# A change to a kernel

A Trainium2 kernel in raw Bass. Each change is traced through the code before it is run; then its result is given, and at the end why.

## The inputs

From the reference program:

~~~python
D_MODEL = 1024
BATCH = 1
SEQ = 256
DEPTH = 4
HEAD_DIM = 128
N_HEADS = D_MODEL // HEAD_DIM
N_DIFF_HEADS = D_MODEL // (2 * HEAD_DIM)
D_FF = 2816
ROPE_THETA = 500000.0
ROT_DIM = HEAD_DIM // 4
Q_BLOCK = 128
N_MIXERS = 3
EPS = 1e-6
NEG = -1e30
SB_NEG = -1e4
N_SB = (DEPTH + 2) // 3
N_DIFF = (DEPTH + 1) // 3
N_FOX = DEPTH // 3
kernel_name = "hybrid_sb_diff_fox_macaron"
F32 = jnp.float32
_drawn_inputs = setup_inputs
def setup_inputs(seed: int = 0) -> dict:
    key = jax.random.key(seed)
    ks = jax.random.split(key, 13)
    D, F = D_MODEL, D_FF
    x = jax.random.normal(ks[0], (BATCH, SEQ, D), F32)
    norm_g = 1.0 + 0.02 * jax.random.normal(ks[1], (DEPTH, 3, D), F32)
    final_g = 1.0 + 0.02 * jax.random.normal(ks[2], (D,), F32)
    ffn_w_gate = jax.random.normal(ks[3], (DEPTH, 2, D, F), F32) * D ** -0.5
    ffn_w_up = jax.random.normal(ks[4], (DEPTH, 2, D, F), F32) * D ** -0.5
    ffn_w_down = jax.random.normal(ks[5], (DEPTH, 2, F, D), F32) * F ** -0.5
    w_qkv = jax.random.normal(ks[6], (DEPTH, D, 3 * D), F32) * D ** -0.5
    w_o = jax.random.normal(ks[7], (DEPTH, D, D), F32) * D ** -0.5
    diff_lambda = 0.1 * jax.random.normal(ks[8], (N_DIFF, 4, HEAD_DIM), F32)
    diff_subln_g = 1.0 + 0.02 * jax.random.normal(ks[9], (N_DIFF, 2 * HEAD_DIM), F32)
    fox_w_f = jax.random.normal(ks[10], (N_FOX, D, N_HEADS), F32) * 0.5 * D ** -0.5
    fox_b_f = 2.0 + 0.1 * jax.random.normal(ks[11], (N_FOX, N_HEADS), F32)
    return {"x": x, "norm_g": norm_g, "final_g": final_g,
            "ffn_w_gate": ffn_w_gate, "ffn_w_up": ffn_w_up, "ffn_w_down": ffn_w_down,
            "w_qkv": w_qkv, "w_o": w_o,
            "diff_lambda": diff_lambda, "diff_subln_g": diff_subln_g,
            "fox_w_f": fox_w_f, "fox_b_f": fox_b_f}
def setup_inputs(seed=0):
    import zlib
    import numpy as np
    out = dict(_drawn_inputs(seed))
    spreads = {}
    factors = {'final_g': 7.805, 'diff_subln_g': 14.876, 'fox_b_f': 31.064, 'fox_w_f': 8.0}
    for name, (base, spread) in spreads.items():
        noise = np.random.default_rng([zlib.crc32(name.encode()), seed]).standard_normal(out[name].shape)
        drawn = base * np.exp(spread * noise) if base else spread * noise
        out[name] = __import__('jax').numpy.asarray(drawn.astype(out[name].dtype))
    for name, factor in factors.items():
        out[name] = (out[name] * factor).astype(out[name].dtype)
    return out
~~~

## The kernel

This version passes the check below. Parts that the changes do not touch are left out, as marked.

~~~python
import math
from contextlib import ExitStack
import numpy as np
import concourse.bass as bass
from concourse import mybir
F32 = mybir.dt.float32
F32R = mybir.dt.float32r
ALU = mybir.AluOpType
ACT = mybir.ActivationFunctionType
AX_X = mybir.AxisListType.X
P = 128
D, T, FF, DEPTH = 1024, 256, 2816, 4
HD = 128
DT = D // P
TB = T // P
COLS = 256
CHUNK = DT * COLS
HALF = CHUNK // 2
UNITS = FF // COLS
SEVEN = 2, 4, 7, 9
PLAIN = [s for s in range(UNITS) if s not in SEVEN and s - 1 not in SEVEN]
PAIRS = D // COLS
FFN_CHUNKS = 3 * UNITS + 3 * len(SEVEN)
ATT_CHUNKS = 4 * PAIRS
CHUNKS = DEPTH * (2 * FFN_CHUNKS + ATT_CHUNKS)
NORMS = 3 * DEPTH + 1
V_BANK = 2, 3, 2, 0
APART = 1, 2, 0, 3
BANKS = 4
HALF_D = D // 2
# ... lines 31 to 35 left out
RAW = 5
# ... lines 37 to 39 left out
EPS = 1e-6
# ... lines 41 to 43 left out
STICK, DIFF, FOX = range(3)
KINDS = [i % 3 for i in range(DEPTH)]
LAM_INIT = 0.8 - 0.6 * math.exp(-0.3 * KINDS.index(DIFF))
ROT = 32
# ... lines 48 to 51 left out
ATT_ORDER = ([("v", 0), ("v", 1), ("q", 0), ("k", 0), ("v", 2), ("v", 3), ("q", 1), ("k", 1)]
             + [x for j in range(2, PAIRS) for x in (("q", j), ("k", j), ("o", j - 2))]
             + [("o", PAIRS - 2), ("o", PAIRS - 1)])
FORMS = "t3", "t2", "t4"
PARTS = "b11", "t1", "t2", "b21", "t3", "t4", "b22"
def chained(s):
    return s in SEVEN and s - 2 in SEVEN
def pair_order(s):
# ... lines 60 to 72 stand in the diff
    order = []
    for s in range(UNITS):
        if s in SEVEN:
            order += pair_order(s)
        elif s - 1 in SEVEN:
            continue
        elif s - 2 in SEVEN:
            order += [("top", s), ("bottom", s), ("down", s - 2), ("down", s - 1)]
# ... lines 81 to 83 left out
FFN_ORDER = ffn_order()
def constants():
# ... lines 86 to 94 left out
    for at, mask in ((C_STRICT_T, strict), (C_CAUSAL, causal)):
        c[:, at:at + P] = mask
        c[:, at + 2 * P:at + 3 * P] = mask
    half = ROT // 2
    inv = np.float32(500000.0) ** (-np.arange(half, dtype=np.float32) * np.float32(2.0) / np.float32(ROT))
    ang = (np.arange(T, dtype=np.float32)[:, None] * inv[None, :].astype(np.float32)).astype(np.float64).T
    for at, f, sign in ((C_COS, np.cos, 1.0), (C_SIN, np.sin, -1.0)):
# ... lines 102 to 106 left out
    for layer in range(DEPTH):
        for part in range(3):
# ... lines 109 to 113 left out
SUMS, EXTRA = RAW, RAW + 1
def plan():
    uses, loads, users, places = [], [], [], {}
    for layer, n, c0, att, no in phases():
        order = ATT_ORDER if att else FFN_ORDER
        for w, (what, j) in enumerate(order, c0):
# ... lines 120 to 123 left out
            if (what, j) == ("b11", SEVEN[0]) and n == 0:
                loads.append(("b11", 0, 0, SEVEN[0], SUMS, None))
            if (what, j) == ("t1", SEVEN[0]) and n == 0:
                loads.append(("b22", 0, 0, SEVEN[0], EXTRA, None))
            if what == "t1":
                uses.append((what, no, j, SUMS, p + 1))
            elif what == "b22":
                uses.append((what, no, j, EXTRA, p + 1))
            elif what in FORMS:
                uses.append((what, no, j, *places[{"t2": "b11", "t3": "b12", "t4": "b21"}[what]]))
            else:
                uses.append((what, no, j, len(users) % RAW, len(users) // RAW + 1))
            for load in ("b12",) if what == "t1" else () if what in (*FORMS, "b22") else (what,):
                r = len(users)
                places[load] = r % RAW, r // RAW + 1
                loads.append((load, layer, n % 3, j, r % RAW, users[r - RAW] if r >= RAW else None))
                users.append(("form", len(FORMS) * (p + 1)) if load == "b11" else
                             ("lo", c0 + order.index(("t4", j)) + 1) if load == "b21" else
                             ("lo", c0 + order.index(("t3", j)) + 1) if load == "b12" else ("lo", w + 1))
# ... lines 143 to 153 stand in the diff
ADD_FROM = [i for i, load in enumerate(LOADS) if load[0] == "b12"]
LAST_SUM = [c for c, use in enumerate(USES) if use[0] == "t1"][-1]
def trunk(nc, stream, x_in, gains, consts, lam_in, subln_in, wf_in, bf_in, final_in, out):
    with ExitStack() as ctx:
        def sb(name, shape, dt=F32):
            return ctx.enter_context(nc.sbuf_tensor(name, shape, dt))
        def sem(name):
            return ctx.enter_context(nc.semaphore(name))
# ... lines 162 to 168 left out
        final_gain = extra[:, 0, 0:D]
# ... lines 170 to 189 left out
        sums = sb("sums", [P, 2, TB])
        mean = sb("mean", [P, TB])
        r_col = sb("r_col", [P, TB])
# ... lines 193 to 213 left out
        acc = ctx.enter_context(nc.psum_tensor("acc", [P, 4, 512], F32))
# ... lines 215 to 222 left out
        acc_ready = sem("acc_ready")
        x_updated = sem("x_updated")
        turned_psum, turned_ready = sem("turned_psum"), sem("turned_ready")
        xg_hi_ready, xg_ready = sem("xg_hi_ready"), sem("xg_ready")
        squares_ready = sem("squares_ready")
# ... lines 228 to 232 left out
        minus_ready, r_neg_ready, final_loaded = sem("minus_ready"), sem("r_neg_ready"), sem("final_loaded")
        token_sums_ready, token_hi_ready, token_lo_ready = (
            sem("token_sums_ready"), sem("token_hi_ready"), sem("token_lo_ready"))
        part_psum, part_copied, pair_sums_ready = sem("part_psum"), sem("part_copied"), sem("pair_sums_ready")
        pair_silu_ready, pair_h_ready = sem("pair_silu_ready"), sem("pair_h_ready")
# ... lines 238 to 268 left out
        last_gained_ready, last_ready = sem("last_gained_ready"), sem("last_ready")
# ... lines 270 to 280 left out
        squares = [wide_flat[:, (BANKS + i) * HALF_D:(BANKS + i + 1) * HALF_D] for i in range(2)]
        attn = work[:, 2:4, 0:TRI]
        last_gained = wide_flat[:, 0:HALF_D]
# ... lines 284 to 293 left out
        both = lambda a: a.unsqueeze(1).broadcast_to([a.shape[0], 2, a.shape[1]])
# ... lines 295 to 300 left out
        S1, S2, S3, S4 = 1, 0, 4, 2
        def token_hi(i):
            if i in (S1, S2):
                at = 0 if i == S1 else 2
                return scratch_r[:, at:at + 2, 2 * T:2 * TRI]
            at = 5 if i == S3 else 3
            return wide_r[:, at * HALF_D:(at + 1) * HALF_D]
        def token_part(i, k):
            at = 0 if i == S1 else 2 if i == S2 else 5 if i == S3 else 3
# ... lines 310 to 316 left out
        def down(w, c):
            return w[:, c % RING, :].rearrange("p (k n) -> p k n", k=2)
        def x_part(bank):
            return x[:, bank % TB, bank // TB * HALF_D:(bank // TB + 1) * HALF_D]
# ... lines 321 to 326 left out
        def banks_of(n):
            return (0, 2, 1, 3) if n == NORMS - 1 else (0, 1, 2, 3)
# ... lines 329 to 364 left out
        block = ctx.enter_context(nc.Block())
# ... lines 366 to 428 left out
        def _(act):
# ... lines 430 to 452 left out
            def split_to(c):
                while split[0] <= min(c, CHUNKS - 1):
                    hi(split[0])
                    split[0] += 1
            def ffn(layer, n, c0, _, f):
# ... lines 458 to 463 left out
                def token_sums_hi(parts):
                    for i in parts:
                        which = (S3, S1, S2, S4)[i]
                        act.wait_ge(token_sums_ready, BANKS * f + i + 1)
                        source = halves(token_sum(which)) if which in (S1, S2) else token_sum(which)
                        nc.scalar.activation(token_hi(which), source, ACT.Copy).then_inc(token_hi_ready, 1)
                def silu(s, tb):
                    act.wait_ge(gu_psum, (f * len(PLAIN) + PLAIN.index(s)) * TB + tb + 1)
                    nc.scalar.activation(hidden_source(s)[tb], unit_bank(s, tb)[:, 0:COLS], ACT.Silu,
                                         scale=r_col[:, tb:tb + 1]).then_inc(silu_ready, 1)
                def plain_step(s):
# ... lines 475 to 492 left out
                    q = c0 + FFN_ORDER.index(("b11", s + 1))
# ... lines 494 to 497 left out
                def pair_step(s):
                    p, q = f * len(SEVEN) + SEVEN.index(s), c0 + FFN_ORDER.index(("b11", s))
# ... lines 500 to 506 stand in the diff
                        act.wait_ge(part_psum, len(PARTS) * p + part_count(s, "t1"))
                        nc.scalar.activation(fifth_copy(s), work[:, 3, :], ACT.Copy).then_inc(part_copied, 1)
                    def sixth_copied():
                        act.wait_ge(part_psum, len(PARTS) * p + part_count(s, "t2"))
                        nc.scalar.activation(first_sum, work[:, chain_bank(s), :], ACT.Copy).then_inc(part_copied, 1)
                    def silu_11():
                        act.wait_ge(part_psum, len(PARTS) * p + part_count(s, "b21"))
                        nc.scalar.activation(first_part[:, 0:COLS], work[:, seed_bank(s), 0:COLS], ACT.Silu,
                                             scale=r_col[:, 0:1]).then_inc(pair_silu_ready, 1)
                    def silu_21():
                        act.wait_ge(part_psum, len(PARTS) * p + part_count(s, "t4"))
                        nc.scalar.activation(pair_h[:], work[:, chain_bank(s), 0:COLS], ACT.Silu,
                                             scale=r_col[:, 1:2]).then_inc(pair_silu_ready, 1)
                    def silu_12():
                        act.wait_ge(r_neg_ready, f + 1)
                        act.wait_ge(pair_sums_ready, 2 * p + sum_count("c12"))
                        nc.scalar.activation(first_sum[:, 0:COLS], first_sum[:, 0:COLS], ACT.Silu,
                                             scale=r_neg[:, 0:1]).then_inc(pair_silu_ready, 1)
                    def silu_22():
                        act.wait_ge(r_neg_ready, f + 1)
                        act.wait_ge(pair_sums_ready, 2 * p + sum_count("c22"))
                        place = fifth_copy(s)[:, 0:COLS]
                        nc.scalar.activation(place, place, ACT.Silu, scale=r_neg[:, 1:2]).then_inc(pair_silu_ready, 1)
# ... lines 530 to 553 left out
                    if s > SEVEN[0]:
                        split_to(q + 6)
                    sixth_copied()
                    split_to(q + 7)
# ... lines 558 to 567 stand in the diff
                    elif s in SEVEN:
                        pair_step(s)
                split_to(c0 + FFN_CHUNKS + 3)
            def attention(layer, n, c0, _, kind):
                first = layer * PAIRS
                kind = KINDS[layer]
                def values(j):
                    split_to(c0 + ATT_ORDER.index(("v", j)) + 3)
                    act.wait_ge(v_psum, first + j + 1)
                    if j == 0:
                        act.wait_ge(r_col_ready, n + 1)
                    half, tb = j // TB, j % TB
                    nc.scalar.activation(v[:, tb, half * HALF_D:(half + 1) * HALF_D], work[:, V_BANK[j], :],
                                         ACT.Identity, scale=r_col[:, tb:tb + 1]).then_inc(v_ready, 1)
# ... lines 582 to 594 left out
                if kind == FOX:
# ... lines 596 to 598 left out
                    nc.scalar.activation(fg[:, 1], fg[:, 1], ACT.Exp, scale=-1.0).then_inc(act_step, 1)
# ... lines 600 to 619 left out
                def mix(b):
# ... lines 621 to 626 left out
                    if b == first + PAIRS - 1:
# ... lines 628 to 632 left out
                        nc.scalar.activation(scratch[:, 2, 0:2 * T], work[:, 0, :], ACT.Square).then_inc(osq_ready, 1)
                        return
                    nc.scalar.activation(head_out, work[:, 0, :], ACT.Copy)
                    nc.scalar.activation(scratch[:, 2, 0:2 * T], work[:, 0, :], ACT.Square).then_inc(osq_ready, 1)
                def sub_norm(b):
                    act.wait_ge(ovar_ready, b - first + 1)
                    nc.scalar.activation(scratch[:, 2, 0:T], scratch[:, 2, 0:T], ACT.Ln).then_inc(act_step, 1)
                    own_step()
                    nc.scalar.activation(scratch[:, 2, 0:T], scratch[:, 2, 0:T], ACT.Exp, scale=-0.5).then_inc(or_ready, 1)
                def sub_norm_split(b):
                    slot = 2 * (b % 2)
                    act.wait_ge(on_ready, b - first + 1)
# ... lines 645 to 648 left out
                def exponentials(a):
                    act.wait_ge(scores_ready, a + 1)
                    if kind == STICK:
                        nc.scalar.activation(s_b, s_a, ACT.Abs).then_inc(act_step, 1)
                        own_step()
                        nc.scalar.activation(s_b, s_b, ACT.Exp, scale=-1.0).then_inc(act_step, 1)
                        own_step()
                        nc.scalar.activation(s_c, s_b, ACT.Ln, bias=1.0).then_inc(exp_ready, 1)
                        act.wait_ge(stick_ready, KINDS[:layer].count(STICK) * PAIRS + a - first + 1)
                        nc.scalar.activation(s_c_hi, s_c, ACT.Copy).then_inc(stick_hi_ready, 1)
                    else:
                        for h in range(2):
                            for tb, cols in enumerate(ROWS):
                                ins = nc.scalar.activation(s_b[:, h, cols], s_a[:, h, cols], ACT.Exp,
                                                           bias=neg_max[:, h, tb:tb + 1],
                                                           accum_out=row_sum[:, h, tb:tb + 1])
                        ins.then_inc(exp_ready, 1)
                for j in range(PAIRS + 1):
                    a, b = first + j, first + j - 1
                    if j < PAIRS:
                        q_chunk = c0 + ATT_ORDER.index(("q", j))
                        split_to(q_chunk + 4)
                    elif kind != DIFF:
# ... lines 672 to 677 stand in the diff
                        mix(b)
                    if 0 < j < PAIRS and kind == DIFF:
                        sub_norm(b)
# ... lines 681 to 683 left out
                split_to(c0 + ATT_CHUNKS + (2 if kind == DIFF else 3))
            def seed_acc(n):
                for bank in range(BANKS):
                    act.wait_ge(turned_ready, BANKS * n + bank + 1)
                    if n:
                        act.wait_ge(x_updated, BANKS * n)
                    else:
                        act.wait_ge(x_loaded[bank // TB], 16)
                    nc.scalar.activation(acc[:, bank, :], x_part(bank), ACT.Identity, scale=2.0).then_inc(acc_seeded, 1)
            def update(n, i):
                bank = banks_of(n)[i]
                act.wait_ge(acc_ready, BANKS * (n - 1) + i + 1)
                nc.scalar.activation(x_part(bank), acc[:, bank, :], ACT.Identity, scale=0.5).then_inc(x_updated, 1)
            def square_sum(n, i):
                bank = banks_of(n)[i]
                if n:
                    act.wait_ge(x_updated, BANKS * (n - 1) + i + 1)
# ... lines 701 to 706 stand in the diff
                nc.scalar.activation(xg_part(xg_hi, bank), turned_gained(bank), ACT.Copy).then_inc(xg_hi_ready, 1)
            def next_input(n):
                if n == 0:
# ... lines 710 to 738 left out
                elif n < NORMS - 1:
# ... lines 740 to 746 left out
                    update(n, 3)
                    square_sum(n, 2)
                    square_sum(n, 3)
                    gained_hi(n, 2)
                    if n % 3 == 0:
                        split_to(split[0])
# ... lines 753 to 760 stand in the diff
                                         scale=r_col[:, 1:2]).then_inc(last_ready, 1)
            act.dma_start(cst[:, C_IDENT:C_LATER], consts[:, C_IDENT:C_LATER]).then_inc(ident_loaded, 16)
            for half in range(2):
                part = slice(half * HALF, (half + 1) * HALF)
                act.dma_start(raw[:, 0, part], stream[0, :, part]).then_inc(raw_loaded[0] if half else raw_half_loaded, 16)
# ... lines 766 to 772 left out
        def _(dve):
# ... lines 774 to 779 left out
            def lo(c):
# ... lines 781 to 784 left out
            def form(what, q):
                no, j = USES[q][1:3]
                p = no * len(SEVEN) + SEVEN.index(j)
                at = {part: q + i for i, (part, _) in enumerate(pair_order(j))}
                t2, t3, t4, b22 = (raw_at(USES[at[part]][3]) for part in ("t2", "t3", "t4", "b22"))
                if what == "t3":
                    dve.wait_ge(raw_loaded[USES[at["t3"]][3]], 16 * USES[at["t3"]][4])
                    dve.wait_ge(b22_loaded, 16 * (p + 1))
                    ins = nc.vector.tensor_tensor(t3, b22, t3, ALU.add)
                elif what == "t2":
                    dve.wait_ge(form_ready, len(FORMS) * p + 1)
                    dve.wait_ge(lo_ready, at["b11"] + 1)
                    ins = nc.vector.tensor_tensor(t2, t3, t2, ALU.add)
                else:
                    dve.wait_ge(form_ready, len(FORMS) * p + 2)
                    dve.wait_ge(lo_ready, at["b21"] + 1)
# ... lines 801 to 812 left out
            def split_to(c):
                while split[0] <= min(c, CHUNKS - 1):
                    lo(split[0])
                    split[0] += 1
# ... lines 817 to 829 left out
            def ffn(layer, n, c0, _, f):
                def hidden_lo(s):
                    u = f * UNITS + s
                    dve.wait_ge(h_hi_ready, u + 1)
                    nc.vector.tensor_tensor(m_lo[:, u % 2 * 2:u % 2 * 2 + 2, :], halves(hidden_bank(s)),
                                            m_hi[:, u % 2 * 2:u % 2 * 2 + 2, :].bitcast(F32),
                                            ALU.subtract).then_inc(h_split, 1)
# ... lines 837 to 839 left out
                def late_token_sums():
                    dve.wait_ge(token_sums_ready, BANKS * f + 2)
                    nc.vector.scalar_tensor_tensor(out=token_sum(S2), in0=token_sum(S1), scalar=-1.0, in1=token_sum(0),
                                                   op0=ALU.mult, op1=ALU.subtract).then_inc(token_sums_ready, 1)
                    dve.wait_ge(token_sums_ready, BANKS * f + 3)
                    nc.vector.scalar_tensor_tensor(out=token_sum(S4), in0=token_sum(2), scalar=-1.0, in1=token_sum(S2),
                                                   op0=ALU.mult, op1=ALU.subtract).then_inc(token_sums_ready, 1)
# ... lines 847 to 853 left out
                def token_sums_lo(parts):
                    for i in parts:
                        which = (S3, S1, S2, S4)[i]
                        dve.wait_ge(token_hi_ready, BANKS * f + i + 1)
                        value, low, high = token_sum(which), wide_r[:, which * HALF_D:(which + 1) * HALF_D], token_hi(which)
                        if which in (S1, S2):
                            value, low = halves(value), halves(low)
                        nc.vector.tensor_tensor(low, value, high.bitcast(F32), ALU.subtract).then_inc(token_lo_ready, 1)
                def gated(s, tb):
                    dve.wait_ge(silu_ready, (f * len(PLAIN) + PLAIN.index(s)) * TB + tb + 1)
                    nc.vector.scalar_tensor_tensor(out=hidden_source(s)[tb], in0=unit_bank(s, tb)[:, COLS:2 * COLS],
                                                   scalar=r_col[:, tb:tb + 1], in1=hidden_source(s)[tb], op0=ALU.mult,
                                                   op1=ALU.mult).then_inc(h_ready, 1)
                def plain_step(s):
                    if s == 0:
# ... lines 869 to 881 left out
                        gated(0, 1)
                        late_token_sums()
                        split_to(c0 + 5)
                        return
                    q = c0 + FFN_ORDER.index(("b11", s + 1))
                    if s == 1:
                        token_sums_lo((0, 1))
                        hidden_lo(0)
                        token_sums_lo((2,))
                    else:
                        split_to(q - 1)
                        hidden_lo(s - 2)
                        hidden_lo(s - 1)
                    form("t3", q)
                    split_to(q)
                    form("t2", q)
                    split_to(q + (1 if n else 0))
                    gated(s, 0)
                    gated(s, 1)
                    split_to(q + 3)
                    if s > 1:
                        form("t4", q)
# ... lines 904 to 908 left out
                def pair_steps(s):
                    p, q = f * len(SEVEN) + SEVEN.index(s), c0 + FFN_ORDER.index(("b11", s))
                    def sum_12():
                        dve.wait_ge(part_copied, 3 * p + 3)
                        dve.wait_ge(part_psum, len(PARTS) * p + part_count(s, "b22"))
                        nc.vector.tensor_tensor(first_sum, work[:, 3, :], first_sum, ALU.add).then_inc(pair_sums_ready, 1)
                    def sum_22():
                        dve.wait_ge(part_copied, 3 * p + 2)
                        dve.wait_ge(part_psum, len(PARTS) * p + part_count(s, "t3"))
# ... lines 918 to 939 stand in the diff
                                                       op1=ALU.mult).then_inc(pair_h_ready, 1)
# ... lines 941 to 962 stand in the diff
                        split_to(q + 4)
                        hidden_lo(s - 1)
                        gate_11()
                        form("t4", q)
                        split_to(q + 8)
                        sum_22()
                        sum_12()
# ... lines 970 to 986 left out
            def attention(layer, n, c0, _, kind):
                kind = KINDS[layer]
                first = layer * PAIRS
# ... lines 990 to 997 left out
                if layer == 0:
                    lp = lam_q[:].rearrange("p (a b) -> p a b", b=2)
                    nc.vector.tensor_tensor(lam_p[:], lp[:, :, 0], lp[:, :, 1], ALU.mult).then_inc(lam_in_ready, 1)
# ... lines 1001 to 1079 left out
                def apart_mean():
                    dve.wait_ge(ovar_psum, PAIRS)
                    nc.vector.tensor_scalar(mean_apart[:], work[:, 3, 0:TB], 1.0 / COLS, EPS, ALU.mult,
                                            ALU.add).then_inc(ovar_ready, 1)
# ... lines 1084 to 1127 left out
                for j in range(PAIRS + 1):
# ... lines 1129 to 1152 left out
                    if j == PAIRS and kind != DIFF:
                        split_to(c0 + ATT_CHUNKS + 1)
                    if j and kind != DIFF:
# ... lines 1156 to 1165 stand in the diff
                        if j < PAIRS - 1:
                            split_to(q_chunk + (5 if j == 1 else 4))
                        sub_norm(b)
# ... lines 1169 to 1183 left out
            def early_update(i):
# ... lines 1185 to 1188 left out
                nc.vector.tensor_tensor(x_part(i), acc[:, i, :], x_part(i), ALU.add).then_inc(x_early, 1)
            def update(n, i):
                bank = banks_of(n)[i]
                dve.wait_ge(acc_ready, BANKS * (n - 1) + i + 1)
                if n == 3 * KINDS.index(DIFF) + 2:
                    dve.wait_ge(r_apart_ready, 1)
                    dve.wait_ge(x_early, i + 1)
                    nc.vector.scalar_tensor_tensor(out=x_part(bank), in0=work[:, APART[i], :],
                                                   scalar=r_apart[:, bank % TB:bank % TB + 1], in1=x_part(bank),
                                                   op0=ALU.mult, op1=ALU.add).then_inc(x_updated, 1)
                    return
                nc.vector.scalar_tensor_tensor(out=x_part(bank), in0=acc[:, bank, :], scalar=1.0, in1=x_part(bank),
                                               op0=ALU.mult, op1=ALU.add).then_inc(x_updated, 1)
            def gained(n, bank):
                by_row = gain[:, n, bank // TB * FIRST_KS:(bank // TB + 1) * FIRST_KS]
                dve.wait_ge(turned_psum, BANKS * n + bank + 1)
# ... lines 1205 to 1211 left out
            def next_input(n):
# ... lines 1213 to 1257 left out
                    gained(n, 3)
                    gained_lo(n, 3)
                else:
                    final_mean(0)
                    final_output(0, 0)
                    final_gained()
                    final_mean(1)
                    final_output(0, 1)
# ... lines 1266 to 1285 stand in the diff
                (attention if phase[3] else ffn)(*phase)
                next_input(phase[1] + 1)
        @block.tensor
        def _(pe):
# ... lines 1290 to 1313 left out
            def contract_last(c, slot, n, seeded=False):
                for i, bank in enumerate(banks_of(n)):
                    contract_bank(c, slot, bank, False, True, seeded=seeded).then_inc(acc_ready, 1)
                    if 0 < i < BANKS - 1 and n < NORMS - 1:
                        turn_part(n, i - 1)
            def turn_part(n, bank):
                if n:
                    pe.wait_ge(x_updated, BANKS * (n - 1) + bank + 1)
# ... lines 1322 to 1331 left out
            def ffn(layer, n, c0, _, f):
# ... lines 1333 to 1385 left out
                def first_step(u):
                    turn_part(n, 2)
                    pe.wait_ge(lo_ready, c0 + 1)
                    pe.wait_ge(xg_ready, BANKS * n + 1)
                    gate_up(u, 0, c0, top)
                    turn_part(n, 3)
                    pe.wait_ge(xg_ready, BANKS * n + 2)
                    gate_up(u, 1, c0, top).then_inc(top_used, 1)
                def quarter(bank, part, c, first, last):
                    pe.wait_ge(lo_ready, c + 1)
                    for k in range(FIRST_KS):
                        a_hi, a_lo = part(k)
                        ins = product(work[:, bank, :], a_hi, a_lo, wide_chunk(w_hi, c)[:, k, :], wide_chunk(w_lo, c)[:, k, :],
                                      start=first and k == 0, stop=last and k == FIRST_KS - 1, skip=True)
                    ins.then_inc(part_psum, 1)
                def pair_step(s):
                    p, q = f * len(SEVEN) + SEVEN.index(s), c0 + FFN_ORDER.index(("b11", s))
                    block_of = lambda tb, half: lambda k: tuple(
                        w[:, half * FIRST_KS + k, tb * P:(tb + 1) * P] for w in (xg_hi, xg_lo))
                    sum_of = lambda i: lambda k: token_part(i, k)
# ... lines 1406 to 1412 stand in the diff
                        quarter(3, sum_of(S1), at["t1"], True, False)
                        pe.wait_ge(part_copied, 3 * p + 1)
                        quarter(seed, block_of(0, 1), at["b21"], False, True)
# ... lines 1416 to 1418 left out
                        quarter(chain, sum_of(S2), at["t2"], False, False)
# ... lines 1420 to 1427 left out
                        pe.wait_ge(pair_sums_ready, 2 * p + sum_count("c22"))
# ... lines 1429 to 1438 left out
                    quarter(chain, block_of(0, 0), at["b11"], True, False)
                    hidden(s - 1)
                    if s == SEVEN[0]:
                        pe.wait_ge(token_lo_ready, BANKS * f + 3)
                    quarter(3, sum_of(S1), at["t1"], True, False)
                    pe.wait_ge(part_copied, 3 * p + 1)
                    quarter(chain, sum_of(S2), at["t2"], False, False)
# ... lines 1446 to 1463 stand in the diff
                            ins = nc.tensor.transpose(hidden_bank(s)[:, t * T + tb * P:t * T + (tb + 1) * P],
                                                      h[:, t * P:(t + 1) * P], ident)
                    ins.then_inc(h_psum, 1)
                def plain_step(s):
                    c = c0 + FFN_ORDER.index(("top", s))
                    after = s - 2 in SEVEN
# ... lines 1470 to 1472 left out
                    if s == 0:
                        first_step(s)
# ... lines 1475 to 1483 stand in the diff
                        gate_up(s, 0, c, top)
                        gate_up(s, 1, c, top).then_inc(top_used, 1)
# ... lines 1486 to 1488 left out
                    for tb in range(TB):
                        if s == 0:
                            pe.wait_ge(xg_ready, BANKS * n + 3 + tb)
# ... lines 1492 to 1506 left out
                def unit_down(s, banks=(0, 1, 2, 3)):
# ... lines 1508 to 1510 left out
                    if s == 0:
                        pe.wait_ge(acc_seeded, BANKS * (f + 1))
# ... lines 1513 to 1524 left out
            def attention(layer, n, c0, _, kind):
                kind = KINDS[layer]
                first = layer * PAIRS
# ... lines 1528 to 1530 left out
                def values(js):
                    half = js[0] // 2
# ... lines 1533 to 1562 left out
                def forget_sums():
                    pe.wait_ge(logits_copied, 1)
                    for tb in range(TB):
                        for i in range(2):
                            at = i * T + tb * P
# ... lines 1568 to 1646 left out
                def apart_squares():
                    pe.wait_ge(osq_ready, PAIRS)
                    for tb in range(TB):
                        for h in range(2):
                            at = h * T + tb * P
# ... lines 1652 to 1741 left out
def kernel(x, norm_g, final_g, ffn_w_gate, ffn_w_up, ffn_w_down, w_qkv, w_o,
# ... lines 1743 to 1751 left out
    half = lambda i: slice(i * HALF_D, (i + 1) * HALF_D)
    quarter = lambda w, i: wide_rows(w[half(i % 2), half(i // 2)])
    both = lambda a, b, i, u: wide_rows(np.concatenate([w[half(i), u * COLS:(u + 1) * COLS] for w in (a, b)], 1))
    chunks = []
    for what, layer, part, j, _, _ in LOADS:
# ... lines 1757 to 1790 left out
~~~

## The check

Each version is built for the chip and then run in the instruction-level simulator with its race detector on. The run must end, and the outputs must be finite and agree with the reference within bounds. A version can fail by a data race, a semaphore race, a deadlock, NaN or inf, wrong values, a read of memory that it has not written, or a refusal by the build. The simulator fills memory that was never written with NaN and refuses most reads of bytes that still belong to an earlier tile.

## Change 1, to the kernel above

~~~diff
--- before.py
+++ after.py
@@ -60,13 +60,13 @@
     if chained(s):
         return [("b11", s), ("t1", s), ("b21", s), ("down", s - 2), ("t2", s), ("b22", s), ("t3", s),
                 ("down", s - 1), ("t4", s)]
-    return [("b11", s), ("t1", s), ("t2", s), ("b21", s), ("t3", s), ("down", s - 1), ("t4", s), ("b22", s)]
+    return [("b11", s), ("t1", s), ("t2", s), ("b21", s), ("t3", s), ("b22", s), ("down", s - 1), ("t4", s)]
 def following(s):
     return SEVEN[SEVEN.index(s) + 1]
 def part_count(s, what):
     return [part for part, unit in pair_order(s) if unit == s].index(what) + 1
-def block_count(s, which):
-    return (("c11", "c22", "c12", "c21") if chained(s) else ("c11", "c22", "c21", "c12")).index(which) + 1
+def block_count(which):
+    return ("c11", "c22", "c12", "c21").index(which) + 1
 def sum_count(which):
     return ("c22", "c12").index(which) + 1
 def ffn_order():
@@ -143,11 +143,9 @@
             if n % 3 and layer < DEPTH - 1 and what == "down" and j in (UNITS - 3, UNITS - 2):
                 load, place, last = ("b11", SUMS, "t1") if j == UNITS - 3 else ("b22", EXTRA, "b22")
                 loads.append((load, layer + 1, 0, SEVEN[0], place, ("lo", c0 + order.index((last, SEVEN[-1])) + 1)))
-            if what == "down" and chained(j + 2):
-                loads.append(("b22", layer, n % 3, j + 2, EXTRA, ("lo", c0 + order.index(("b22", j)) + 1)))
             if what == "down" and j + 1 in SEVEN[:-1]:
                 loads.append(("b11", layer, n % 3, following(j + 1), SUMS, ("lo", c0 + order.index(("t1", j + 1)) + 1)))
-            if what == "t4" and j in SEVEN[:-1] and not chained(following(j)):
+            if what == "t4" and j in SEVEN[:-1]:
                 loads.append(("b22", layer, n % 3, following(j), EXTRA, ("lo", c0 + order.index(("b22", j)) + 1)))
     return uses, loads
 USES, LOADS = plan()
@@ -500,7 +498,7 @@
                     def seeded():
                         act.wait_ge(part_psum, len(PARTS) * p + part_count(s, "b11"))
                         if chained(s):
-                            act.wait_ge(pair_h_ready, 4 * (p - 1) + block_count(s - 2, "c21"))
+                            act.wait_ge(pair_h_ready, 4 * (p - 1) + block_count("c21"))
                         nc.scalar.activation(work[:, seed_bank(s), :], work[:, chain_bank(s), :],
                                              ACT.Copy).then_inc(part_copied, 1)
                     def fifth_copied():
@@ -558,10 +556,11 @@
                     silu_11()
                     split_to(q + 8)
                     silu_22()
+                    split_to(q + 9)
+                    silu_12()
                     split_to(q + 10)
                     silu_21()
                     split_to(q + 11)
-                    silu_12()
                 for s in range(UNITS):
                     if s in PLAIN:
                         plain_step(s)
@@ -672,6 +671,8 @@
                         split_to(c0 + ATT_CHUNKS + 1)
                     if j:
                         weights(b)
+                    if j == PAIRS and kind == DIFF:
+                        split_to(c0 + ATT_CHUNKS + 1)
                     if j < PAIRS:
                         split_to(q_chunk + (5 if j else 6))
                     if j:
@@ -701,6 +702,12 @@
                 if n or i >= 2:
                     act.wait_ge(squares_ready, BANKS * n + i - 1)
                 nc.scalar.activation(squares[i % 2], x_part(bank), ACT.Square, scale=D ** -0.5,
+                                     accum_out=sums[:, bank // TB, bank % TB:bank % TB + 1]).then_inc(squares_ready, 1)
+            def last_square_sum(i):
+                n, bank = NORMS - 1, banks_of(NORMS - 1)[i]
+                act.wait_ge(acc_ready, BANKS * (n - 1) + i + 1)
+                act.wait_ge(squares_ready, BANKS * n + i - 1)
+                nc.scalar.activation(squares[i % 2], acc[:, bank, :], ACT.Square, scale=D ** -0.5,
                                      accum_out=sums[:, bank // TB, bank % TB:bank % TB + 1]).then_inc(squares_ready, 1)
             def gained_hi(n, bank):
                 act.wait_ge(turned_ready, BANKS * n + bank + 1)
@@ -753,8 +760,7 @@
                     gained_hi(n, 3)
                 else:
                     for i in range(BANKS):
-                        update(n, i)
-                        square_sum(n, i)
+                        last_square_sum(i)
                     act.wait_ge(last_gained_ready, 1)
                     act.wait_ge(r_col_ready, NORMS + 1)
                     nc.scalar.activation(last_gained, last_gained, ACT.Identity,
@@ -918,22 +924,22 @@
                         place = fifth_copy(s)
                         nc.vector.tensor_tensor(place, work[:, chain_bank(s), :], place, ALU.add).then_inc(pair_sums_ready, 1)
                     def gate_11():
-                        dve.wait_ge(pair_silu_ready, 4 * p + block_count(s, "c11"))
+                        dve.wait_ge(pair_silu_ready, 4 * p + block_count("c11"))
                         nc.vector.scalar_tensor_tensor(out=first_part[:, 0:COLS], in0=work[:, seed_bank(s), COLS:2 * COLS],
                                                        scalar=r_col[:, 0:1], in1=first_part[:, 0:COLS], op0=ALU.mult,
                                                        op1=ALU.mult).then_inc(pair_h_ready, 1)
                     def gate_21():
-                        dve.wait_ge(pair_silu_ready, 4 * p + block_count(s, "c21"))
+                        dve.wait_ge(pair_silu_ready, 4 * p + block_count("c21"))
                         nc.vector.scalar_tensor_tensor(out=pair_h[:], in0=work[:, chain_bank(s), COLS:2 * COLS],
                                                        scalar=r_col[:, 1:2], in1=pair_h[:], op0=ALU.mult,
                                                        op1=ALU.mult).then_inc(pair_h_ready, 1)
                     def gate_12():
-                        dve.wait_ge(pair_silu_ready, 4 * p + block_count(s, "c12"))
+                        dve.wait_ge(pair_silu_ready, 4 * p + block_count("c12"))
                         nc.vector.scalar_tensor_tensor(out=first_sum[:, 0:COLS], in0=first_sum[:, COLS:2 * COLS],
                                                        scalar=r_neg[:, 0:1], in1=first_sum[:, 0:COLS], op0=ALU.mult,
                                                        op1=ALU.mult).then_inc(pair_h_ready, 1)
                     def gate_22():
-                        dve.wait_ge(pair_silu_ready, 4 * p + block_count(s, "c22"))
+                        dve.wait_ge(pair_silu_ready, 4 * p + block_count("c22"))
                         place = fifth_copy(s)
                         nc.vector.scalar_tensor_tensor(out=place[:, 0:COLS], in0=place[:, COLS:2 * COLS],
                                                        scalar=r_neg[:, 1:2], in1=place[:, 0:COLS], op0=ALU.mult,
@@ -941,22 +947,20 @@
                     def first_of_chain():
                         if s == SEVEN[0]:
                             hidden_lo(s - 1)
-                        split_to(q + 5)
-                        if s == SEVEN[0]:
                             token_sums_lo((3,))
                         split_to(q + 6)
                         gate_11()
                         sum_22()
                         split_to(q + 7)
+                        sum_12()
                         split_to(q + 8)
                         gate_22()
+                        gate_12()
                         split_to(q + 9)
                         form("t3", q + 8)
                         gate_21()
-                        sum_12()
                         split_to(q + 10)
                         form("t2", q + 8)
-                        gate_12()
                         hidden_lo(s)
                         split_to(q + 11)
                     def second_of_chain():
@@ -1156,10 +1160,10 @@
                         mix(b)
                     if j == PAIRS and kind == DIFF:
                         apart_split(b)
+                        split_to(c0 + ATT_CHUNKS + 1)
+                        apart_mean()
                         for i in range(BANKS - 1):
                             early_update(i)
-                        apart_mean()
-                        split_to(c0 + ATT_CHUNKS + 1)
                         dve.wait_ge(r_apart_ready, 1)
                     elif j and kind == DIFF:
                         sub_norm_mean(b)
@@ -1266,20 +1270,20 @@
                     final_output(1, 0)
             def final_mean(tb):
                 dve.wait_ge(squares_ready, BANKS * (NORMS - 1) + 2 * tb + 2)
-                nc.vector.scalar_tensor_tensor(out=mean[:, tb:tb + 1], in0=sums[:, 0, tb:tb + 1], scalar=EPS,
+                nc.vector.scalar_tensor_tensor(out=mean[:, tb:tb + 1], in0=sums[:, 0, tb:tb + 1], scalar=4 * EPS,
                                                in1=sums[:, 1, tb:tb + 1], op0=ALU.add,
                                                op1=ALU.add).then_inc(mean_ready, 1)
             def final_output(tb, half):
                 dve.wait_ge(r_col_ready, NORMS + tb)
                 dve.wait_ge(final_loaded, 16)
-                part = x_part(TB * half + tb)
-                nc.vector.scalar_tensor_tensor(out=part, in0=part, scalar=r_col[:, tb:tb + 1],
+                bank = TB * half + tb
+                nc.vector.scalar_tensor_tensor(out=x_part(bank), in0=acc[:, bank, :], scalar=r_col[:, tb:tb + 1],
                                                in1=final_gain[:, half * HALF_D:(half + 1) * HALF_D],
                                                op0=ALU.mult, op1=ALU.mult).then_inc(y_ready, 1)
             def final_gained():
-                dve.wait_ge(x_updated, BANKS * (NORMS - 1))
+                dve.wait_ge(acc_ready, BANKS * (NORMS - 1))
                 dve.wait_ge(final_loaded, 16)
-                nc.vector.tensor_tensor(last_gained, x_part(3), final_gain[:, HALF_D:], ALU.mult).then_inc(last_gained_ready, 1)
+                nc.vector.tensor_tensor(last_gained, acc[:, 3, :], final_gain[:, HALF_D:], ALU.mult).then_inc(last_gained_ready, 1)
             dve.wait_ge(gain_loaded, 16)
             next_input(0)
             for phase in phases():
@@ -1406,7 +1410,7 @@
                     chain, seed = chain_bank(s), seed_bank(s)
                     at = {part: q + i for i, (part, unit) in enumerate(pair_order(s)) if unit == s}
                     if chained(s):
-                        pe.wait_ge(pair_h_ready, 4 * (p - 1) + block_count(s - 2, "c11"))
+                        pe.wait_ge(pair_h_ready, 4 * (p - 1) + block_count("c11"))
                         quarter(chain, block_of(0, 0), at["b11"], True, False)
                         pair_hidden(s - 2)
                         pe.wait_ge(pair_sums_ready, 2 * (p - 1) + sum_count("c12"))
@@ -1446,18 +1450,18 @@
                     quarter(seed, block_of(0, 1), at["b21"], False, True)
                     pe.wait_ge(part_copied, 3 * p + 3)
                     quarter(chain, sum_of(S3), at["t3"], False, False)
+                    if s == SEVEN[0]:
+                        pe.wait_ge(token_lo_ready, BANKS * (f + 1))
+                    quarter(3, sum_of(S4), at["b22"], False, True)
                     unit_down(s - 1).then_inc(down_used, 1)
                     pe.wait_ge(pair_sums_ready, 2 * p + sum_count("c22"))
                     quarter(chain, block_of(1, 1), at["t4"], False, True)
-                    if s == SEVEN[0]:
-                        pe.wait_ge(token_lo_ready, BANKS * (f + 1))
-                    quarter(3, sum_of(S4), at["b22"], False, True)
                 def pair_hidden(s):
                     second = s - 1 in SEVEN
                     first = s - second
                     p = f * len(SEVEN) + SEVEN.index(first)
                     for block in ("c12", "c22") if second else ("c11", "c21"):
-                        pe.wait_ge(pair_h_ready, 4 * p + block_count(first, block))
+                        pe.wait_ge(pair_h_ready, 4 * p + block_count(block))
                     for t in range(2):
                         for tb in range(TB):
                             h = (first_sum, fifth_copy(first))[tb] if second else (first_part, pair_h)[tb]
@@ -1475,9 +1479,9 @@
                     elif after:
                         p = f * len(SEVEN) + SEVEN.index(s - 2)
                         pe.wait_ge(lo_ready, c + 1)
-                        pe.wait_ge(pair_h_ready, 4 * p + block_count(s - 2, "c11"))
+                        pe.wait_ge(pair_h_ready, 4 * p + block_count("c11"))
                         gate_up(s, 0, c, top)
-                        pe.wait_ge(pair_h_ready, 4 * p + block_count(s - 2, "c21"))
+                        pe.wait_ge(pair_h_ready, 4 * p + block_count("c21"))
                         gate_up(s, 1, c, top).then_inc(top_used, 1)
                     else:
                         pe.wait_ge(lo_ready, c + 1)
~~~

### Trace

1. Hunks in order.
 - `pair_order`, non-chained: `b22` moves from index 7 to index 5; `down(s-1)` goes 5→6 and `t4` 6→7. `block_count` loses its `s` argument and fixes the order c11, c22, c12, c21.
 - `plan()`: the special `b22` load for a chained `following` is dropped; every `t4` with j in SEVEN[:-1] now loads the next `b22` into EXTRA.
 - Scalar `pair_step`: `silu_12` moves ahead of `silu_21`, behind `split_to(q + 9)`.
 - Scalar attention: an extra `split_to(c0 + ATT_CHUNKS + 1)` at j == PAIRS for DIFF.
 - Scalar: `last_square_sum` reads `acc` in place of update plus square on x.
 - Vector: gates use the new counts; `first_of_chain` reordered; attention tail reordered; final output and gain read `acc`, final mean with 4*EPS.
 - Tensor: `b22` quarter into bank 3 goes before `unit_down(s - 1)` and `t4`; counts renamed.

2. Order of parts. SEVEN = 2, 4, 7, 9; chained(4) and chained(9) hold, so 2 and 7 use the plain list. New list for s=2: q+0 b11, q+1 t1, q+2 t2, q+3 b21, q+4 t3, q+5 b22, q+6 down(1), q+7 t4. `part_count` gives b11 1, t1 2, t2 3, b21 4, t3 5, b22 6, t4 7. Tensor issue: chain b11, bank 3 t1, chain t2, seed b21, chain t3, bank 3 b22, down(1), chain t4. Each `quarter` increments `part_psum`, so the counts match the issue order. For chained units, PARTS has seven members in both lists. Closed.

3. Does the Vector engine's `form` wait for what it needs? It takes `at` from `pair_order(j)`, positions recomputed. `form("t4", q)` waits `form_ready >= 3p + 2` and `lo_ready >= at["b21"] + 1` = q+4. t4 for s=2 sits at q+7 and is called in the step before or in the pair; the raw slot users `("lo", c0 + order.index(("t4", j)) + 1)` for b21 follow the list. The split of t4 at q+7 must come after its form. In `plain_step(1)` forms t3 and t2 come first; for s > 1 t4 is there too. For s=2, `second_of`/first paths shown have `form("t4")` at a q+4 point in the chained branch; for s=2 the diff's `first_of_chain` has `split_to(q + 6)`, `split_to(q + 7)` with no t4 form.

4. So is t4 for s=2 formed before `split_to(q + 7)`? `plain_step` at s=1 runs `form("t3", q)`, `split_to(q)`, `form("t2", q)`, ..., `split_to(q + 3)`, then `if s > 1: form("t4", q)`; lines 904 to 908 follow unseen and may handle s=1. Before the change t4 was at q+6 and Vector split to q+5 and then q+6; the old code put nothing but `token_sums_lo((3,))` between, so the form stood ahead in the unseen lines. `split_to` is inclusive, so `split_to(q + 3)` ends after b21; t4 is formed from b21 raw and t2. Formed earlier, it remains valid at q+7. Closed as far as printed.

5. b22 at q+5 reads EXTRA. Form t4 reads `b22` perhaps, and form t3 does `t3 = b22 + t3`; b22 itself is only read, and its split to hi/lo now comes one or two slots earlier. The new load of b22 for the chained follower waits `("lo", index(("b22", j)) + 1)`: lo of b22 done. Could form t4, which runs earlier in Vector order (step 4), still read EXTRA? It is earlier on the same engine, so `lo_ready` at b22 follows it in order. The Scalar hi of b22 must precede lo, since lo subtracts hi. The overwrite is ordered.

6. Load position. Before: for chained unit 4, b22 was loaded at `down` j=2, after b22(2). In the unchained list down(1) has j=1 and t4 has j=2. In FFN_ORDER, unit 2's t4 at q+7 now comes after b22 at q+5, so loading at "t4" is late enough. It is the load list position, in the queue order of LOADS. Deadlock test: the chained unit's form t3 is called at `form("t3", q + 8)` where q+8 is the next `b11`. It waits `b22_loaded >= 16*(p+1)`. The load is issued at plan position q+7 with its wait on lo of q+5 +1 = c0-relative q+6. Vector reaches `split_to(q + 6)`, `(q+7)`, `(q+8)` before `form("t3", q+8)`: lo(q+5) done earlier. For a chained unit 4: pair list b11, t1, b21, down 2, t2, b22, t3, down 3, t4; its t4 is last, after b22, for loading unit 7's b22. That path existed already. Loads queued behind it: entries after q+7 such as unit 4's b12 (at t1) come later, and earlier entries hold earlier waits. The b11 load at `down` j+1 in SEVEN: down(1) at q+6 waits lo of t1(2) at q+1, satisfied. No cycle.

7. `form("t3", q + 8)` is called after `split_to(q + 9)`. q+8 is `b11` of unit 4? The first list has 8 items, q..q+7, but `ffn_order` may put ("top", s)-like entries between; a chained unit's b11 at q+8 is consistent with the t3 index. b11 at q+8 splits in place at q+8 and t1 at q+9. `form t2` waits lo of b11 at q+9, reached. Then t2 position is q+8+4 = q+12, formed at the `split_to(q + 10)` point, before `split_to(q + 11)`. t1 at q+9 uses SUMS. Both unchanged. Closed.

8. Scalar pair order: silu_11, split q+8, silu_22, split q+9, silu_12, split q+10, silu_21, split q+11. `pair_silu_ready` counts: c11 1, c22 2, c12 3, c21 4, equal to `block_count`. Vector gate order for first_of_chain: gate_11, gate_22, gate_12, gate_21 gives `pair_h_ready` 1, 2, 3, 4. For a chained s, old order was already c11, c22, c12, c21, and the Scalar function `pair_step` appears to have the chained branch elsewhere.

9. Dependencies across engines. silu_12 waits `pair_sums_ready >= 2p + 2`. Vector: gate_11, sum_22, split q+7, sum_12, split q+8, gate_22, gate_12. sum_12 waits `part_copied >= 3p + 3` and `part_psum >= 7p + 6` (b22). Tensor issues b22 before unit_down(1) and t4, and needs lo q+6 for it. Vector has done `split_to(q + 6)`, so lo(q+5) and lo(q+6) exist. Scalar hi for q+6: in the s > SEVEN[0] tail `split_to(q + 6)`, sixth copy, `split_to(q + 7)`. Scalar's sixth copy waits t2, which needs lo(q+2). silu_11 waits b21. Vector's split q+8 needs Scalar hi up to q+8, issued by `split_to(q + 8)` ahead of silu_22. silu_22 waits sum_22, which Vector performs before split q+7. Tensor t3 waits `part_copied 3p + 3`. No cycle.

10. For s=2, b22 waits `token_lo_ready >= 4(f+1)`. Vector's `token_sums_lo((3,))` stands at the start of `first_of_chain`, before `split_to(q + 6)`, after `hidden_lo(1)`. hidden_lo(1) waits `h_hi_ready`, needing Tensor `hidden(1)`, issued after b11 and before t1. token hi for index 3 comes from Scalar `token_sums_hi`, in left-out lines 475 to 492, whose order before was sufficient with Vector's call after `split_to(q + 5)`. Now Vector calls it earlier, without its own lo of q+5 first. If Scalar's `token_sums_hi((3,))` follows a wait that needs lo(q+5), a cycle could form. Scalar waits printed in `pair_step`: seeded (b11), fifth (t1), sixth (t2, lo q+2). Lo up to q+3 is done in plain_step(1) via `split_to(q + 3)`. silu_11 needs b21, at q+3: also available. A hi slot wait on reuse in the `w_hi` ring is unseen. None of the printed waits needs lo q+4.

11. Does bank 3 tolerate b22 before t4? Bank 3 carries t1 then b22: its S1 copy is `fifth_copied`, and `part_copied 3p + 1`, for the `seeded` copy, is awaited by Tensor right after t1. Tensor also waits 3p+3 before t3. sum_12 reads bank 3 after `part_psum` b22. The accumulating b22 starts with flags `False`, so it adds to t1. Does `unit_down(1)` in between touch bank 3 of `work`? It writes `acc`. The next writer of bank 3 is chained t1 after waiting `pair_sums_ready >= 2(p-1) + 2`. Closed. First_sum is written by sixth copy, then sum_12; `part_copied 3p + 3` orders it.

12. sum_22 reads the chain bank after t3 (count 5); Tensor's t4 waits `pair_sums_ready` c22 = 1. Still sum_22 first. Vector gate_21 reads chain after silu_21 (t4). Chained Tensor writes `chain_bank(4)` for b11 after `pair_h_ready` count c11; seeded waits c21. If chain_bank(4) equals seed_bank(2), c11 suffices, as gate_11 frees it. Seed_bank(4) = chain_bank(2) is freed at c21 = 4, now waiting for all four. Vector reaches gate_21 after `split_to(q + 9)` and `form("t3", q+8)`; it needs no chained result. Scalar's silu_21 precedes seeded. Tensor `pair_hidden(2)` waits c11, c21. Plain `after` waits for s=4 or 9's c11, c21; the latter is now count 4, as it was for chained units. Closed.

13. Attention, DIFF tail. Vector now: `apart_split`, `split_to(c0 + ATT_CHUNKS + 1)`, `apart_mean` (waits `ovar_psum`), early updates, wait `r_apart_ready`. Scalar gets `split_to(c0 + ATT_CHUNKS + 1)` after `weights(b)` and before `mix`. Vector's lo there needs Scalar hi, which is now emitted before mix. Could Scalar's hi block? It needs ring slots freed by Tensor for chunk numbers minus RING. ATT_CHUNKS is 16, so the split runs to c0+17. The slot of c0+17 is held by chunk c0+17-RING. If RING is small, freeing that needs o-chunk use, which needs mix by Scalar at j == PAIRS. For kind != DIFF, the same call stands at the same place before `weights(b)`: `elif kind != DIFF: ... split_to(c0 + ATT_CHUNKS + 1)` at j == PAIRS, before mix. The Tensor o-order for o(PAIRS-2) at c0+14, o(PAIRS-1) at c0+15 is common. Slots to c0+17 with those two unused need RING >= 4, and chunk c0+13 (k 3) used. In non-DIFF this completes under identical Scalar position, though DIFF's `o` handling with APART banks may delay o of b-1; then RING of 4 plus o(PAIRS-2) at c0+14 remains held, still enough only if RING >= 4. Plan RING is unseen, and raw loads depend on lo from Vector: c0+17 raw reuses RAW=5 slots, freed by lo of c0+12, which Vector did before. Nothing printed blocks.

14. Final norm. acc is seeded with 2x by Scalar (`scale=2.0`), and the FFN total is added, so acc = 2x + ffn; old Scalar update gave 0.5*acc. The final norm is now on acc = 2·x: mean of squares is 4·mean, plus 4*EPS, so r halves; output acc·r·gain is equal. D**-0.5 scale stays. Values agree. `r_col_ready` is unchanged.

15. Sync at the end: `last_square_sum` waits `acc_ready >= 4(n-1)+i+1` with the same counts as `update`; for i = 0, 1 `squares_ready >= 4n + i - 1`, as before. `x_updated` for the last norm is no longer incremented. Its readers: `turn_part` (n < NORMS-1 only), `seed_acc`, `square_sum` (replaced by `last_square_sum` at the last norm), `final_gained` changed to `acc_ready`. The banks differ from `acc_ready` order by `banks_of`; index 3 waits the full count. `final_output(0, half)` waits `r_col_ready`, which follows squares 2tb+2, so banks 0 and 2 (tb 0) are both finished; banks 1 and 3 for tb 1.

16. PSUM conflicts: Vector `final_output` reads acc banks 0, 2 while Scalar squares banks 1, 3, different banks. `final_gained` reads bank 3 on Vector after `acc_ready` is full, while Scalar's `last_square_sum(3)` reads acc bank 3 after the same `acc_ready` value. banks_of gives 0, 2, 1, 3, so i=3 is bank 3. Does anything order them? Vector's order: `final_mean(0)`, `final_output(0,0)`, `final_gained`, `final_mean(1)`. final_gained follows final_mean(0), waiting squares +2, and `r_col_ready`; `final_mean(1)` waiting +4 comes after. So Vector's read of bank 3 is not behind Scalar's square 3. Both engines read bank 3 unordered. The Trainium skill's PSUM page says two engines on one bank and quadrant at once collide, reads against reads included. Scalar: last_square_sum(2), then (3); meanwhile Scalar also computes r for tb 0 perhaps between, unseen; the printed loop runs all four squares in succession. If Scalar produces r_col for tb 0 itself after its loop, `final_output(0,0)` waiting on `r_col_ready` would put Vector behind square 3.

17. The loop is `for i in range(BANKS): last_square_sum(i)`, then `last_gained_ready`, then `r_col_ready >= NORMS + 1`, a Scalar wait on `r_col_ready`: r_col comes from another engine, since Scalar waits for it without computing it there. So r_col for tb 0 can arrive while Scalar does squares 2 and 3. Vector's path to final_gained: mean, r, one 512 output; Scalar: two 512 squares. Nothing enforces the order. Whether the simulator's race detector flags two reads of a bank is the residual doubt.

18. Forecast: ordering in the feed-forward changes and values close. The one open access is Vector's `final_gained` on `acc[:, 3, :]` against Scalar's square of the same bank, both released by the same `acc_ready` count; a bank conflict is possible but read against read, and depends on timing.

Verdict before the run: it passes the check (chance of passing: 62 in 100).

### Result

The version failed with a data race.

~~~text
PsumBankConflict: PSUM bank conflict (core 0): DVE READ(acc) and the earlier Activation READ(acc) both use PSUM bank 3, partitions 0-31, and nothing orders them: the earlier instruction is Activation instruction #1127 and engine DVE is only synchronized with Activation instructions through #1125.
Prior Instruction I-3726 : ACT Activation wait:S[squares_ready]>=50 out=[dt.float32@wide_set+2560:[[3072, 128], [1, 512]], dt.float32@sums_set+3:[[4, 128], [1, 1]]] in=[dt.float32@acc_set+1536:[[2048, 128], [1, 512]], 0, 0.03125, 0] func=ActivationFunctionType.Square  update:S[squares_ready]++1
Current Instruction I-6400 : DVE TensorTensor wait:S[final_loaded]>=16 out=[dt.float32@wide_set:[[3072, 128], [1, 512]]] in=[dt.float32@acc_set+1536:[[2048, 128], [1, 512]], dt.float32@extra_set+512:[[4096, 128], [1, 512]]] op=AluOpType.mult  update:S[last_gained_ready]++1
~~~

## Trying a fix

Step 16 found it: I-3726 is `last_square_sum(3)`, whose `squares_ready` wait is 48 + 3 - 1 = 50, and I-6400 is `final_gained`. Both read bank 3 after `acc_ready` 48. The repair makes `final_gained` wait for all 52 squares.

~~~diff
--- before.py
+++ after.py
@@ -1283,4 +1283,5 @@
             def final_gained():
                 dve.wait_ge(acc_ready, BANKS * (NORMS - 1))
+                dve.wait_ge(squares_ready, BANKS * NORMS)
                 dve.wait_ge(final_loaded, 16)
                 nc.vector.tensor_tensor(last_gained, acc[:, 3, :], final_gain[:, HALF_D:], ALU.mult).then_inc(last_gained_ready, 1)
~~~

The count `BANKS * NORMS` is 52, reached when the fourth final square completes, so Scalar has left bank 3 before Vector reads it. Scalar waits for `last_gained_ready` only after its four squares, so the added wait closes no cycle. `final_output` already follows the squares of its own banks through `r_col_ready`. The remaining risk is a left-out reader of `x_updated`, which no longer gets its last four increments. Chance of passing: 90 in 100.

The patched version passed the check.

The run confirms that the added wait clears the conflict and that no second fault follows in the simulator; the patched version was not run on a chip. The patch cures the fault. The overlap of `final_gained` with the fourth square, which it ends, was the fault itself. It leaves the `acc_ready` wait redundant, since `last_square_sum(3)` already waits for 48. The forecast's ordering of `final_output` through `r_col_ready` rests partly on left-out lines, but the printed `squares_ready` waits in `final_mean`, which VectorE passes first, order it without them.

## Why change 1 failed

By the Trainium skill's PSUM page, two engines on one bank and quadrant at once collide, reads included, so a shared wait on the producer is not enough; on a chip an overlap raises the error and readers mostly get wrong data. Before the change, `final_gained` read `x_part(3)` in SBUF after `x_updated` reached 48, which put ScalarE's read of bank 3 in `update` ahead of it.

The trace in hindsight. Steps 16 and 17 found the exact pair and step 16 cited the rule "reads against reads included". Step 17 then set it aside: "Whether the simulator's race detector flags two reads of a bank is the residual doubt", and step 18 ranked it as "possible but read against read" and forecast a pass. The printed counts settled it: `final_mean(0)` waits for 50, `last_square_sum(3)` brings the count to 52, and no printed VectorE wait on `squares_ready` before `final_gained` is for 51 or more. Timing does not matter to a detector of missing order. The patched version waits for 52 and passed.

Step 12 also erred: "Plain `after` waits for s=4 or 9's". PLAIN is 0, 1, 6, so only s = 6 takes that branch, with unit 4; 9 + 2 is no unit. Unit 4 is chained, so its count for c21 was 4 already and the conclusion stands. Step 13 erred in "chunk c0+13 (k 3)": `ATT_ORDER` puts k 3 at c0 + 12 and o 1 at c0 + 13. Its "identical Scalar position" is wrong too: for the other kinds the call stands before `weights(b)`, while the new call for DIFF stands after it. The reported fault does not lie there.

To carry over. When a change makes an engine read a result from PSUM instead of an SBUF copy, list every other engine's access, read or write, to that bank in the same quadrants and check that each pair is ordered, one way or the other; a shared wait on the producer does not do that, and reads against reads count.
